# A change to a kernel

A Trainium2 kernel in raw Bass. Each change is traced through the code before it is run; then its result is given, and at the end why.

## The inputs

From the reference program:

~~~python
D_MODEL = 1024
BATCH = 1
SEQ = 512
DEPTH = 1
A_HEADS = 8
A_HEAD_DIM = 64
A_WIDTH = A_HEADS * A_HEAD_DIM
MOBA_BLOCK = 256
MOBA_TOPK = 3
MOBA_QCHUNK = 32
ROPE_THETA = 10000.0
B_HEADS = 4
B_HEAD_DIM = 128
B_WIDTH = B_HEADS * B_HEAD_DIM
MLSTM_CHUNK = 64
CONV_WIDTH = 4
D_FF = ((8 * D_MODEL + 3 * 256 - 1) // (3 * 256)) * 256
NORM_EPS = 1e-6
IN_SIZES = [A_WIDTH, A_WIDTH, A_WIDTH,
            2 * B_WIDTH,
            B_WIDTH, B_WIDTH,
            B_HEADS, B_HEADS,
            D_MODEL, D_MODEL]
IN_WIDTH = sum(IN_SIZES)
IN_SPLITS = [int(s) for s in np.cumsum(IN_SIZES)[:-1]]
CHUNK = 64
QBLK = 128
A_QBLK = CHUNK
HEAD_DIM = 64
A_DIM = A_HEADS * HEAD_DIM
IDX_HEADS = 8
IDX_DIM = 64
TOPK_MAX = 256
B_HEADS_2 = 8
B_DIM = B_HEADS_2 * HEAD_DIM
C_HEADS = 4
C_HEAD_DIM = 128
C_DIM = C_HEADS * C_HEAD_DIM
N_MEM = 256
N_BRANCH = 3
D_FF_2 = ((8 * D_MODEL // 3 + 255) // 256) * 256
REL_BUCKETS = 32
REL_MAX_DIST = 128
EPS = 1e-6
N_IN = sum(SPLIT_SIZES)
def setup_inputs(seed=0):
    out = dict(first_inputs(seed))
    for name, value in second_inputs(seed + 1).items():
        if name != "x":
            out[name + "_2"] = value
    return out
def setup_inputs(seed=0):
    import zlib
    import numpy as np
    out = dict(_drawn_inputs(seed))
    spreads = {}
    factors = {'b_igate': 64.0,
     'mlstm_norm_g': 3.429,
     'b_gate_2': 8.0,
     'g_mem_2': 8.0,
     'g_mix_post_2': 3.449,
     'g_ffn_pre_2': 3.342,
     'g_ffn_post_2': 16.196,
     'rel_bias_2': 4.226}
    for name, (base, spread) in spreads.items():
        noise = np.random.default_rng([zlib.crc32(name.encode()), seed]).standard_normal(out[name].shape)
        drawn = base * np.exp(spread * noise) if base else spread * noise
        out[name] = __import__('jax').numpy.asarray(drawn.astype(out[name].dtype))
    for name, factor in factors.items():
        out[name] = (out[name] * factor).astype(out[name].dtype)
    return out
~~~

## The kernel

This version passes the check below. Parts that the changes do not touch are left out, as marked.

~~~python
from contextlib import ExitStack, contextmanager
import numpy as np
import concourse.bass as bass
from concourse import mybir
from concourse.alu_op_type import AluOpType as ALU
F32 = mybir.dt.float32
F32R = mybir.dt.float32r
BF16 = mybir.dt.bfloat16
ACT = mybir.ActivationFunctionType
AX = mybir.AxisListType
P = 128
T = 512
QT = T // P
DM = 1024
KT = DM // P
MEM = 256
FF = 2816
FT = FF // P
NHA, DA = 8, 64
NHB, DB = 4, 128
# ... lines 21 to 25 left out
DENSE_SCALE = float(np.float32(DB ** -0.5))
IW_SCALE = float(np.float32(NHA ** -0.5))
# ... lines 28 to 35 stand in the diff
FIRST = {}
UNITS = 0
for _name, _n in STAGES:
    FIRST[_name] = UNITS
    UNITS += _n
VEC = {}
# ... lines 42 to 46 left out
NVEC = _c
TAB = {}
# ... lines 49 to 54 left out
KEPT = TAB["perm"]
class Tally:
    def __init__(self, eng, sem):
        self.eng, self.sem, self.base, self.local = eng, sem, 0, 0
    def value(self):
        return self.base + self.local
    def mark(self, ins):
        self.local += 1
        ins.then_inc(self.sem, 1)
    def step(self, ins):
        self.mark(ins)
        self.eng.wait_ge(self.sem, self.value())
# ... lines 67 to 69 left out
def repeat(eng, n, body):
# ... lines 71 to 75 left out
    for (t, per), s in zip(body, starts):
        assert t.local == per, (t.sem, t.local, per)
        t.base, t.local = s + n * per, 0
def build(nc, stream, xT, memT, vecs, tabs, relb, outT):
    with ExitStack() as ctx, ExitStack() as work:
        place = [(nc.sbuf_base + 63) // 64 * 64]
        def at(name, shape, dt, offset):
            return nc.alloc_sbuf_tensor_at(name, shape, dt, offset=offset)
# ... lines 84 to 88 left out
        def sem(name):
            return ctx.enter_context(nc.semaphore(name))
        K = 1024
        w_raw = fixed("w_raw", [P, R, DM], F32)
        w_hi = fixed("w_hi", [P, R, DM], F32R)
        w_lo = fixed("w_lo", [P, R, DM], F32R)
# ... lines 95 to 100 stand in the diff
        kept = fixed("kept", [P, KEPT], F32)
        identb = fixed("identb", [P, P], BF16)
        maska = fixed("maska", [P, P], BF16)
        maskb = fixed("maskb", [P, P], BF16)
        vec = fixed("vec", [P, NVEC], F32)
        small = fixed("small", [P, 16], F32)
# ... lines 107 to 110 left out
        ones = kept[:, TAB["ones"]:TAB["ones"] + P]
        negtri = kept[:, TAB["negtri"]:TAB["negtri"] + P]
        negones = kept[:, TAB["negones"]:TAB["negones"] + P]
        before = kept[:, TAB["before"]:TAB["before"] + P]
        upto = kept[:, TAB["upto"]:TAB["upto"] + P]
# ... lines 116 to 124 stand in the diff
        ya_hi = ar("ya_hi", [P, 4, T], F32R, 0)
        ya_lo = ar("ya_lo", [P, 4, T], F32R, 8)
        qkb = ar("qkb", [P, 8, T], F32, 24)
        yb_hi = ar("yb_hi", [P, 4, T], F32R, 24)
        yb_lo = ar("yb_lo", [P, 4, T], F32R, 32)
        vb = ar("vb", [P, QT, T], F32, 40)
        sob = ar("sob", [P, 4, T], F32, 48)
# ... lines 132 to 165 left out
        bias = ar("bias", [P, NHA, T], F32, 83)
# ... lines 167 to 171 left out
        soft = [st[2], st[3], tmp[4], tmp[5]]
        sums = [tmp[2], tmp[3], ar("sum2", [P, T], F32, 74), ar("sum3", [P, T], F32, 76)]
# ... lines 174 to 182 stand in the diff
        landed = [sem(f"landed{s}") for s in range(R)]
        hi_ready = sem("hi_ready")
        lo_ready = sem("lo_ready")
        w_used = sem("w_used")
        bank_free = [sem(f"bank_free{b}") for b in range(8)]
        loads = {n: sem(f"ld_{n}") for n in ("x", "mem", "vec", "kept", "masks", "rope", "bias_in", "g1", "g2", "bias", "ikdup")}
        dve_step = sem("dve_step")
        act_step = sem("act_step")
        pe_step = sem("pe_step")
        consts = sem("consts")
        nsem = {}
        def named(n):
            if n not in nsem:
# ... lines 196 to 203 stand in the diff
            return named("norm_" + kind), before_it + value
        A_STEPS = [(h, t) for h in range(NHA) for t in range(QT)]
        C_STEPS = [(h, t) for h in range(NHB) for t in range(QT)]
        B_STEPS = [(h, i) for h in range(NHA) for i in reversed(range(QT))]
# ... lines 208 to 210 left out
            return 6 + (h // 2) % 2
        probs = [tmp[0], tmp[1], tmp[4], tmp[5]]
# ... lines 213 to 224 stand in the diff
            sp.dma_start(sin[:], tabs[:, TAB["sin"]:TAB["sin"] + T]).then_inc(loads["rope"], 16)
            sp.dma_start(sel[:], tabs[0:4, TAB["sel"]:TAB["sel"] + T]).then_inc(loads["rope"], 16)
            sp.dma_start(buckets[:], tabs[0:32, TAB["buckets"]:TAB["buckets"] + 640]).then_inc(loads["bias_in"], 16)
            sp.dma_start(relb_in[:], relb).then_inc(loads["bias_in"], 16)
            with sp.Fori(1, UNITS // R) as i:
                for s in range(R):
                    sp.wait_ge(lo_ready, i * R + (s - R + 1))
                    sp.dma_start(w_raw[:, s], stream[bass.ds(i * R + s, 1)].rearrange("a p n -> (a p) n"))\
                      .then_inc(landed[s], 16)
            for t in range(UNITS // R * R, UNITS):
                sp.wait_ge(lo_ready, t - R + 1)
                sp.dma_start(w_raw[:, t % R], stream[t]).then_inc(landed[t % R], 16)
            for k in range(KT):
                sp.wait_ge(named("y_out"), k + 1)
                sp.dma_start(outT[:, k], hT[:, k]).then_inc(out_done, 16)
            sp.wait_ge(out_done, 16 * KT)
# ... lines 241 to 252 left out
        def _(pe):
            uses = [Tally(pe, bank_free[b]) for b in range(8)]
            mine = Tally(pe, pe_step)
            def acquire(b):
                v = uses[b].value()
                if not (isinstance(v, int) and v == 0):
                    pe.wait_ge(bank_free[b], v)
                uses[b].use()
# ... lines 261 to 264 left out
            def tile_unit(t, slot, b, xh, xl, n=T):
                pe.wait_ge(lo_ready, t + 1)
                acquire(b)
                for k in range(KT):
                    c = slice(k * P, k * P + P)
                    m = split_mm(ps[:, b, 0:n], w_hi[:, slot, c], w_lo[:, slot, c], xh[:, k], xl[:, k],
                                 k == 0, k == KT - 1)
                m.then_inc(w_used, 1)
            def two_units(t, xh, xl, n, ready):
                pe.wait_ge(lo_ready, t + 2)
                acquire(0)
                acquire(1)
                for k in range(KT):
                    pe.wait_ge(*(of_norm(*ready, k + 1) if isinstance(ready, tuple) else (ready, k + 1)))
                    c = slice(k * P, k * P + P)
                    for j in range(2):
                        slot = (t + j) % R
                        m = split_mm(ps[:, j, 0:n], w_hi[:, slot, c], w_lo[:, slot, c], xh[:, k], xl[:, k],
                                     k == 0, k == KT - 1)
                        if k == KT - 1:
                            m.then_inc(w_used, 1)
            def quarter(name, q, off=0):
# ... lines 287 to 295 left out
                if q % 4 == 3:
                    m.then_inc(w_used, 1)
            def token_unit(t, j, banks, xh, xl):
# ... lines 299 to 307 left out
                m.then_inc(w_used, 1)
            def up_unit(t, slot, yh, yl, base=2):
# ... lines 310 to 316 left out
                m.then_inc(w_used, 1)
            def tiles(name, n, xh, xl, cols=T, ready=None):
                u = FIRST[name]
                if ready:
                    two_units(u, xh, xl, cols, ready)
                for j in range(2 if ready else 0, n):
                    tile_unit(u + j, (u + j) % R, j % 2, xh, xl, cols)
            def tokens(name, banks, xh, xl):
                for j in range(4):
                    token_unit(FIRST[name] + j, j, banks, xh, xl)
            def tiles_loop(name, n, xh, xl, ready):
# ... lines 328 to 332 left out
                if turns > 1:
                    with repeat(pe, turns - 1, [(uses[0], turn // 2), (uses[1], turn // 2)]) as i:
                        for j in range(turn):
# ... lines 336 to 342 stand in the diff
                    order = [(n, k2) for n in range(4) for k2 in range(2)] if last else \
                        [(n, k2) for k2 in range(2) for n in range(4)]
                    for n, k2 in order:
                        b = banks[n]
                        if first and k2 == 0:
                            acquire(b)
                        c = slice(k2 * T + n * P, k2 * T + n * P + P)
                        m = split_mm(ps[:, b, :], w_hi[:, slot, c], w_lo[:, slot, c], xh(k2), xl(k2),
                                     first and k2 == 0, last and k2 == 1)
                        if last and k2 == 1 and n < 3:
                            m.then_inc(named(name), 1)
                    m.then_inc(w_used, 1)
                def sides(k):
                    return (lambda k2: a_hi[:, k + k2]), (lambda k2: a_lo[:, k + k2])
# ... lines 357 to 362 stand in the diff
                            return lambda k2: side[:, bass.ds(i * (2 * R) + (2 * (1 + j) + k2), 1)]\
                                .rearrange("p a n -> p (a n)")
                        unit(i * R + (u + 1 + j), (u + 1 + j) % R, dyn(a_hi), dyn(a_lo))
# ... lines 366 to 375 stand in the diff
                        pe.wait_ge(bank_free[b], uses[b].value())
            def softmax_attention(name, steps, head_q, head_k, keys, values, extra, out_of, opens, ready, between=None, off=0):
                n = len(steps)
                for s, v in ready:
# ... lines 380 to 412 left out
            def tmp_acc(name):
                return tmp[2][:, 0:MEM] if name == "n_mem" else tmp[2][:, :]
# ... lines 415 to 417 left out
                return lambda h, t: x[64 * (h % 2):64 * (h % 2) + 64, h // 2, t * P:t * P + P]
# ... lines 419 to 438 stand in the diff
            for j in range(4):
                tile_unit(u + j, (u + j) % R, (j + 1) % 2, u_hi, u_lo)
            tokens("va", [2, 3, 4, 5], u_hi, u_lo)
            pe.wait_ge(loads["rope"], 64)
# ... lines 443 to 458 left out
            def mean_square(h):
                pe.wait_ge(named("ml_sq"), h + 1)
                acquire(5)
                pe.matmul(ps[:, 5, :], ones, tmp[1][:, :], start=True, stop=True).then_inc(named("ml_ms"), 1)
# ... lines 463 to 501 left out
            pe.wait_ge(named("yb_done"), 4)
            u = FIRST["up1"]
            for j in range(8):
                yh, yl = (ya_hi, ya_lo) if j % 2 == 0 else (yb_hi, yb_lo)
                up_unit(u + j, (u + j) % R, yh, yl, 2 * (j % 2))
# ... lines 507 to 515 stand in the diff
            pe.wait_ge(named("iwt_done"), 1)
            acquire(6)
            for t in range(QT):
                m = pe.matmul(ps[:, 6, NHA * t:NHA * t + NHA], iwt[:, t * P:t * P + P], ident[0:NHA, 0:NHA],
# ... lines 520 to 522 left out
            pe.wait_ge(loads["ikdup"], 16)
# ... lines 524 to 609 left out
        def _(act):
            own = Tally(act, act_step)
# ... lines 612 to 615 left out
            def feed(t, slot, turn):
                act.wait_ge(landed[slot], 16 * turn + 16)
                if not (isinstance(t, int) and t < R):
                    act.wait_ge(w_used, t - (R - 1))
                act.activation(w_hi[:, slot], w_raw[:, slot], ACT.Copy).then_inc(hi_ready, 1)
            def feed_after(t):
                if t + AHEAD < UNITS:
                    feed(t + AHEAD, (t + AHEAD) % R, (t + AHEAD) // R)
# ... lines 624 to 626 left out
            def norm_act(name, src, n):
                for k in range(KT):
                    square(name, src, n, k)
                root(name, n)
            def square(name, src, n, k):
                if k == 0:
                    own.step(act.activation(tmp[2][:, 0:n], src(k), ACT.Square))
                    act.sem_inc(named("norm_sq"), 1)
                else:
# ... lines 636 to 645 stand in the diff
                    norm_hi_tile(name, dst, n, k)
            def norm_hi_tile(name, dst, n, k):
                act.wait_ge(*of_norm(name, "u", k + 1))
                act.activation(dst[:, k], tmp[4 + k % 2][:, 0:n], ACT.Copy).then_inc(named("norm_hi"), 1)
            def copies(name, n, dst, off=0, scale=1.0, cols=T, func=ACT.Copy):
                for j in range(n):
                    t = FIRST[name] + j
                    feed_after(t)
                    act.wait_ge(w_used, t + 1)
# ... lines 655 to 658 left out
            def token_copies(name, banks, dst):
                for j in range(4):
                    feed_after(FIRST[name] + j)
                act.wait_ge(w_used, FIRST[name] + 4)
# ... lines 663 to 682 left out
            def softmax_act(name, steps, keys, biased, opens_after, yhi, between=None):
                n = len(steps)
                for i in range(n + 5):
# ... lines 686 to 695 left out
                    if i < n:
# ... lines 697 to 699 left out
                        act.activation(probs[c][:, 0:nk], probs[c][:, 0:nk] if biased else ps[:, 2 + i % 2, 0:nk],
                                       ACT.Exp, bias=small[:, c:c + 1], scale=-1.0 if biased else 1.0,
                                       accum_out=small[:, 4 + c:5 + c]).then_inc(named(name + "_p"), 1)
                    s = i - 5
                    if s >= 0 and opens_after(*steps[s]) is not None:
                        y, b = opens_after(*steps[s])
                        act.wait_ge(named(name + "_av"), s + 1)
                        act.activation(yhi[:, y], ps[:, b, :], ACT.Copy).then_inc(named(name + "_yhi"), 1)
            def pair_end(h, t):
                return (h // 2, 6 + (h // 2) % 2) if h % 2 == 1 and t == QT - 1 else None
            def head_end(h, t):
# ... lines 711 to 759 stand in the diff
            own.step(act.activation(rows[:, 0, :], ps[0:4, 0, :], ACT.Copy))
# ... lines 761 to 766 stand in the diff
                if j == 0:
                    act.wait_ge(named("rows_abs"), 1)
                    own.step(act.activation(rows[:, 2, :], rows[:, 2, :], ACT.Exp))
                    act.activation(rows[:, 2, :], rows[:, 2, :], ACT.Ln, bias=1.0).then_inc(named("rows_ln"), 1)
# ... lines 771 to 776 stand in the diff
                feed_after(t)
                act.wait_ge(w_used, t + 1)
                b = (j + 1) % 2
                own.step(act.activation(sob[:, j], ps[:, b, :], ACT.Sigmoid))
# ... lines 781 to 784 left out
            for j in range(8):
                t = FIRST["qa"] + j
                feed_after(t)
                act.wait_ge(w_used, t + 1)
# ... lines 789 to 792 left out
                own.step(act.activation(tmp[j % 2][:, :], ps[:, j % 2, :], ACT.Copy,
                                        scale=DA ** -0.5 if j < 4 else 1.0))
# ... lines 795 to 797 left out
            own.step(act.activation(acol[:, :], ps[:, 2, 0:QT * NHB], ACT.Copy))
# ... lines 799 to 824 stand in the diff
            u = FIRST["up1"]
            for j in range(8):
                feed_after(u + j)
                for g in range(2):
                    k = 2 * (j // 2) + g
                    x = (g1a if j % 2 == 0 else g1b)[k]
                    act.wait_ge(named(("gate1a" if j % 2 == 0 else "gate1b") + "_copied"), k + 1)
                    act.activation(x[:, :], x[:, :], ACT.Sigmoid).then_inc(named("gate1"), 1)
            exponentials()
            def merge_act():
                u = FIRST["up2a"]
                sigmoids()
                for j in range(4):
                    feed_after(u + j)
                    for k in (2 * j, 2 * j + 1):
                        act.wait_ge(named("gate2a_copied"), k + 1)
                        act.activation(g2a[:, k], g2a[:, k], ACT.Sigmoid,
                                       bias=vec[:, VEC["bg"] + k:VEC["bg"] + k + 1]).then_inc(named("gate2a"), 1)
                u = FIRST["merge2"]
                used = Tally(act, named("merge2_gused"))
                with repeat(act, 4, [(own, 4), (used, 4)]) as i:
                    for j, kind in enumerate("ggbggc"):
# ... lines 847 to 850 left out
                        act.wait_ge(w_used, i * 6 + (u + j + 1))
# ... lines 852 to 859 left out
            def out_act(name, norm_name, src):
                u = FIRST[name]
                for j in range(8):
                    feed_after(u + j)
                    act.wait_ge(named(name + "_done"), j + 1)
# ... lines 865 to 870 stand in the diff
                made = named(name + "_e")
                def epilogue(t, j):
                    if j % 2 == 0:
                        act.wait_ge(w_used, t + 1)
                        act.wait_ge(named(name + "_eused"), used.value() + 1)
                        used.use()
                        act.activation(tmp[0][:, :], ps[:, 0, :], ACT.Sigmoid).then_inc(made, 1)
                ffn_e["more"] = [(used, R)]
# ... lines 879 to 887 stand in the diff
                            feed_loop(u + 1, j, i, R)
                    feed_after(u + 10)
                else:
                    for j in range(1, 11):
                        feed_after(u + j)
                for k in range(4 * half, 4 * half + 4):
# ... lines 894 to 905 stand in the diff
            act.dma_start(bias[:, :, :], bass.AP(g_rep.tensor, 127, [[NHA * 640 - 1, P], [640, NHA], [1, T]]))\
               .then_inc(loads["bias"], 16)
# ... lines 908 to 910 left out
            act.wait_ge(w_used, t + 1)
            own.step(act.activation(ik[0:64, :], ps[0:64, 0, :], ACT.Copy))
            act.dma_start(ik[64:128, :], ik[0:64, :]).then_inc(loads["ikdup"], 16)
# ... lines 914 to 921 left out
            def cq_copy(j):
                act.wait_ge(w_used, FIRST["cq"] + j + 1)
# ... lines 924 to 927 left out
            for s, (t, h) in enumerate(I_STEPS):
# ... lines 929 to 935 left out
                own.step(act.activation(tmp[2 + s % 2][:, 0:KEYS[t]], ps[:, 2 + s % 4, 0:KEYS[t]], ACT.Relu,
                                        scale=DA ** -0.5))
# ... lines 938 to 945 left out
            for s in range(n + 3):
                q = s // 4 - 1
                if s % 4 == 1 and 0 <= q < 8:
                    act.wait_ge(w_used, FIRST["aq"] + q + 1)
                    b = (q + 1) % 2
                    own.step(act.activation((aq if q < 4 else ak)[:, q % 4, :], ps[:, b, :], ACT.Copy,
                                            scale=DA ** -0.5 if q < 4 else 1.0))
# ... lines 953 to 956 left out
                if s < n:
# ... lines 958 to 963 left out
                    act.activation(st[1][:, 0:w], st[0][:, 0:w], ACT.Ln, bias=1.0).then_inc(named("sb_ln"), 1)
# ... lines 965 to 974 left out
                if s >= 3:
                    j = s - 3
                    h, i = B_STEPS[j]
                    if h % 2 == 1 and i == 0:
                        act.wait_ge(named("sb_av"), j + 1)
                        act.activation(y2b_hi[:, h // 2], ps[:, pair_bank(h), :], ACT.Copy).then_inc(named("sb_yhi"), 1)
# ... lines 981 to 995 left out
        def _(dve):
            own = Tally(dve, dve_step)
            step = own.step
            def v(name, k):
                return vec[:, VEC[name] + k:VEC[name] + k + 1]
            def add_square(name, n, k):
                dve.wait_ge(*of_norm(name, "sq", k + 1))
                if k == 0:
                    return
                step(dve.tensor_tensor(tmp[2][:, 0:n], tmp[2][:, 0:n], tmp[k % 2][:, 0:n], ALU.add))
                dve.sem_inc(named("norm_add"), 1)
                if k == KT - 1:
                    dve.sem_inc(named("norm_acc"), 1)
            def norm_split(name, gain, src, n, hi, lo):
                dve.wait_ge(*of_norm(name, "rs", 1))
                def low(k):
                    dve.wait_ge(*of_norm(name, "hi", k + 1))
                    step(dve.tensor_tensor(lo[:, k], tmp[4 + k % 2][:, 0:n], hi[:, k].bitcast(F32), ALU.subtract))
                    dve.sem_inc(named("norm_lo"), 1)
                for k in range(KT):
                    step(dve.scalar_tensor_tensor(out=tmp[4 + k % 2][:, 0:n], in0=src(k), scalar=v(gain, k),
                                                  in1=tmp[3][:, 0:n], op0=ALU.mult, op1=ALU.mult))
                    dve.sem_inc(named("norm_u"), 1)
                    if k >= 1:
                        low(k - 1)
                low(KT - 1)
            def filled(name, k, kept_at, off=0):
                dve.wait_ge(w_used, FIRST[name] + k + 1)
# ... lines 1024 to 1026 left out
            def softmax_dve(name, steps, keys, biased, opens_after, yhi, ylo, between=None, kept_at=None, off=0):
                n = len(steps)
                for i in range(n + 6):
                    if between and i % 4 == 1 and 1 < i < n + 4:
                        filled(between, i // 4 - 1, kept_at, off)
                    if i < n:
# ... lines 1033 to 1035 left out
                        src = ps[:, 2 + i % 2, 0:nk]
# ... lines 1037 to 1047 left out
                    if 0 <= s < n:
# ... lines 1049 to 1051 left out
                        dve.tensor_scalar(probs[c][:, 0:nk], probs[c][:, 0:nk], small[:, 9 + c:10 + c], None,
                                          ALU.mult).then_inc(named(name + "_pn"), 1)
# ... lines 1054 to 1063 left out
                return (h, 6 + h % 2) if t == QT - 1 else None
            step(dve.memset(small[:, 8:9], EPS))
# ... lines 1066 to 1075 stand in the diff
            step(dve.tensor_scalar(rows[:, 0, :], rows[:, 0, :], vec[0:4, VEC["bi"]:VEC["bi"] + 1], None, ALU.add))
            step(dve.tensor_scalar(rows[:, 1, :], rows[:, 1, :], vec[0:4, VEC["bf"]:VEC["bf"] + 1], None, ALU.add))
            step(dve.scalar_tensor_tensor(out=rows[:, 2, :], in0=rows[:, 1, :], scalar=-1.0, in1=rows[:, 1, :],
                                          op0=ALU.mult, op1=ALU.min))
            dve.sem_inc(named("rows_abs"), 1)
            step(dve.memset(rows[:, 7, :], 1.0))
            def conv(j):
# ... lines 1083 to 1085 left out
                dve.wait_ge(w_used, t + 1)
# ... lines 1087 to 1115 left out
            dve.wait_ge(loads["rope"], 64)
            for j in range(8):
# ... lines 1118 to 1121 left out
                step(dve.tensor_tensor(tmp[2][:, :], ps[:, 6 + j % 2, :], sin[:, :], ALU.mult))
                dve.sem_inc(bank_free[6 + j % 2], 1)
                step(dve.tensor_tensor(dst, dst, tmp[2][:, :], ALU.add))
# ... lines 1125 to 1130 stand in the diff
                    n = T - i * P
                    step(dve.tensor_scalar(em[i % 2][:, 0:n], ps[:, 7, i * P:T],
                                           acol[:, NHB * i + h:NHB * i + h + 1], 0.0, ALU.add, ALU.min))
                    dve.sem_inc(named("ml_arg"), 1)
                arg(0)
                for i in range(QT):
# ... lines 1137 to 1147 left out
                    if QT * h + i >= 2:
                        dve.wait_ge(named("ml_nd"), QT * h + i - 1)
# ... lines 1150 to 1155 stand in the diff
                step(dve.scalar_tensor_tensor(out=tmp[1][:, :], in0=ps[:, 5, :], scalar=-1.0, in1=tmp[1][:, :],
                                              op0=ALU.mult, op1=ALU.max))
                dve.sem_inc(bank_free[5], 1)
                step(dve.reciprocal(tmp[1][:, :], tmp[1][:, :]))
# ... lines 1160 to 1173 stand in the diff
                step(dve.tensor_scalar(hi, acc, 1.0, None, ALU.mult))
                step(dve.tensor_tensor(lo, acc, hi.bitcast(F32), ALU.subtract))
            for j in range(8):
                dve.wait_ge(w_used, FIRST["up1"] + j + 1)
# ... lines 1178 to 1188 left out
            def merge_dve():
                for j in range(4):
                    dve.wait_ge(w_used, FIRST["up2a"] + j + 1)
# ... lines 1192 to 1197 left out
                made = Tally(dve, named("merge2_ge"))
                dve.sem_inc(named("merge2_gused"), 2)
                with repeat(dve, 4, [(own, 12), (made, 4)]) as i:
                    for br in range(2):
                        made.use()
                        made.use()
                        dve.wait_ge(named("merge2_ge"), made.value())
                        dve.wait_ge(w_used, i * 6 + (u + 3 * br + 3))
# ... lines 1206 to 1216 left out
            for j in range(KT):
                dve.wait_ge(w_used, FIRST["out1"] + j + 1)
# ... lines 1219 to 1225 left out
            def ffn_dve(name):
                u, per = FIRST[name], 2 * R
                made = Tally(dve, named(name + "_e"))
                dve.sem_inc(named(name + "_eused"), 1)
                def pair(t, k):
                    made.use()
                    dve.wait_ge(named(name + "_e"), made.value())
# ... lines 1233 to 1235 left out
                    dve.wait_ge(w_used, t + 2)
# ... lines 1237 to 1248 left out
            def down_ready(name, n):
                if n < 3:
                    dve.wait_ge(named(name), n + 1)
# ... lines 1252 to 1257 stand in the diff
                    down_ready(name, n)
                    step(dve.tensor_tensor(hT[:, k], ps[:, b, :], hT[:, k], ALU.add))
# ... lines 1260 to 1264 left out
            dve.wait_ge(*of_norm("n_fin", "rs", 1))
            for k in range(KT):
                step(dve.scalar_tensor_tensor(out=hT[:, k], in0=hT[:, k], scalar=v("fin", k), in1=tmp[3][:, :],
                                              op0=ALU.mult, op1=ALU.mult))
                dve.sem_inc(named("fin_x"), 1)
# ... lines 1270 to 1275 stand in the diff
                dve.wait_ge(named("ix_r"), s + 1)
# ... lines 1277 to 1302 left out
            for s in range(n + 3):
                if s < n:
# ... lines 1305 to 1310 left out
                    sp = soft[s % 4]
# ... lines 1312 to 1338 left out
            dve.wait_ge(loads["bias"], 16)
            softmax_dve("dsa", A_STEPS, KEYS, True, pair_end, y2a_hi, y2a_lo, "gate2a", lambda k: g2a[:, k])
            merge_dve()
            for j in range(KT):
                dve.wait_ge(w_used, FIRST["out2"] + j + 1)
# ... lines 1344 to 1349 left out
            def post(name, gain, src, signal):
                dve.wait_ge(*of_norm(name, "rs", 1))
# ... lines 1352 to 1388 left out
def weight_stream(a):
# ... lines 1390 to 1393 left out
    def padded(*pieces):
        out, at = [], 0
        for start, piece in pieces:
            out += [np.zeros((DM, start - at), np.float32), piece]
            at = start + piece.shape[1]
# ... lines 1399 to 1403 left out
        "mk": [k_tiles(cols(kv, 0, 512))], "mv": [k_pairs(cols(kv, 512, 512))],
        "gif": [k_tiles(padded((0, cols(w1, 3584, 4)), (32, cols(w1, 3588, 4))))],
        "qkb": [k_tiles(cols(w1, 1536, 1024))], "vb": [k_pairs(cols(w1, 2560, 512))],
        "ob": [k_tiles(cols(w1, 3072, 512))], "va": [k_pairs(cols(w1, 1024, 512))],
        "qa": [k_tiles(cols(w1, 0, 512))], "ka": [k_tiles(cols(w1, 512, 512))],
        "gate1a": [k_tiles(cols(w1, 3592, DM))], "gate1b": [k_tiles(cols(w1, 3592 + DM, DM))],
        "up1": [x[j:j + 1] for j in range(4) for x in (up_tiles(a["w_proj_a"][0]), up_tiles(a["w_proj_b"][0]))],
        "out1": [k_tiles(a["w_out"][0])], "ffn1": [ffn(gu)],
# ... lines 1412 to 1441 left out
def tables():
# ... lines 1443 to 1461 left out
    half = DA // 2
# ... lines 1463 to 1495 left out
~~~

## The check

Each version is built for the chip and then run in the instruction-level simulator with its race detector on. The run must end, and the outputs must be finite and agree with the reference within bounds. A version can fail by a data race, a semaphore race, a deadlock, NaN or inf, wrong values, a read of memory that it has not written, or a refusal by the build. The simulator fills memory that was never written with NaN and refuses most reads of bytes that still belong to an earlier tile. The race detector takes semaphore waits and drains, with what follows from them, as order. Queue order serves between TensorE's matmuls and transposes, except in the row-tile case below; on another engine it does not order a compute instruction's write after an earlier compute instruction's read, whatever the distance. It also counts as data races, when nothing orders them, two engines on one PSUM bank and 32-partition quadrant, reads included; two matmuls from different row tiles of one tiling mode into one bank and quadrant; and two Pool instructions in which different Q7 cores both read or both write the same 16 partitions, the cores being counted from each operand's start partition. A wait on an engine's compute instruction covers its earlier compute instructions. Most reads of SBUF or PSUM bytes last written under another tensor's name are refused, padding included.

## Change 1, to the kernel above

~~~diff
--- before.py
+++ after.py
@@ -28,8 +28,8 @@
 R = 3
 AHEAD = R - 1
 STAGES = [
-    ("mk", 4), ("mv", 4), ("gif", 1), ("qkb", 8), ("vb", 4), ("ob", 4), ("va", 4), ("qa", 4), ("ka", 4),
-    ("gate1a", 8), ("gate1b", 8), ("up1", 8), ("out1", 8), ("ffn1", 44), ("down1a", 11), ("down1b", 11),
+    ("gif", 1), ("qkb", 8), ("vb", 4), ("ob", 4), ("va", 4), ("qa", 4), ("ka", 4),
+    ("gate1a", 8), ("gate1b", 8), ("up1", 8), ("out1", 8), ("ffn1", 44), ("down1a", 11), ("down1b", 11), ("mk", 4), ("mv", 4),
     ("iq", 4), ("ikw", 1), ("cq", 4), ("bv", 4), ("av", 4), ("bq", 4), ("bk", 4), ("aq", 4), ("ak", 4),
     ("gate2a", 8), ("up2a", 4), ("merge2", 24), ("out2", 8), ("ffn2", 44), ("down2a", 11), ("down2b", 11),
 ]
@@ -95,6 +95,7 @@
         u_hi = fixed("u_hi", [P, KT, T], F32R)
         o3 = at("o3", [P, KT, T], F32, place[0] - KT * T * 4)
         u_lo = fixed("u_lo", [P, KT, T], F32R)
+        um_lo = at("um_lo", [P, KT, MEM], F32R, place[0] - KT * MEM * 4)
         hT = fixed("hT", [P, KT, T], F32)
         mk = fixed("mk", [P, NHB, MEM], F32)
         mv = fixed("mv", [P, MEM // P, T], F32)
@@ -116,9 +117,8 @@
         def ar(name, shape, dt, kib):
             return at(name, shape, dt, arena + int(kib * K))
         tmp = [ar(f"tmp{i}", [P, T], F32, 99 + 2 * i) for i in range(6)]
-        um_hi = ar("um_hi", [P, KT, MEM], F32R, 0)
-        um_lo = ar("um_lo", [P, KT, MEM], F32R, 8)
-        mem_in = ar("mem_in", [P, KT, MEM], F32, 16)
+        um_hi = ar("um_hi", [P, KT, MEM], F32R, 88)
+        mem_in = ar("mem_in", [P, KT, MEM], F32, 88)
         qa = ar("qa", [P, 4, T], F32, 0)
         ka = ar("ka", [P, 4, T], F32, 8)
         va = ar("va", [P, QT, T], F32, 16)
@@ -174,9 +174,9 @@
         zero_l = ar("zero_l", [P, P], BF16, 72)
         zero_r = ar("zero_r", [P, T], BF16, 73)
         tab_in = ar("tab_in", [P, 2 * P], F32, 96)
-        buckets = ar("buckets", [32, 640], F32, 60)
-        relb_in = ar("relb_in", [32, NHA], F32, 63)
-        gvals = ar("gvals", [NHA, 640], F32, 64)
+        buckets = ar("buckets", [32, 640], F32, 0)
+        relb_in = ar("relb_in", [32, NHA], F32, 3)
+        gvals = ar("gvals", [NHA, 640], F32, 4)
         ps = ctx.enter_context(nc.psum_tensor("ps", [P, 8, T], F32))
         g_one = nc.dram_tensor("g_one", [NHA * 640], F32, kind="Internal").ap()
         g_rep = nc.dram_tensor("g_rep", [P * NHA * 640], F32, kind="Internal").ap()
@@ -196,8 +196,8 @@
                 nsem[n] = sem(n)
             return nsem[n]
         out_done = sem("out_done")
-        NORMS = ["n_mem", "n_mix", "n_ffn", "n_fin", "n_mix2", "n_post2", "n_ffn2", "n_fpost2"]
-        SPLITS = ["n_mem", "n_mix", "n_ffn", "n_mix2", "n_ffn2"]
+        NORMS = ["n_mix", "n_ffn", "n_mem", "n_fin", "n_mix2", "n_post2", "n_ffn2", "n_fpost2"]
+        SPLITS = ["n_mix", "n_ffn", "n_mem", "n_mix2", "n_ffn2"]
         PER_NORM = {"sq": KT, "add": KT - 1, "acc": 1, "ms": 1, "rs": 1}
         def of_norm(name, kind, value):
             before_it = NORMS.index(name) * PER_NORM[kind] if kind in PER_NORM else SPLITS.index(name) * KT
@@ -213,12 +213,12 @@
         probsT = [tmp[2], tmp[3]]
         @block.sync
         def _(sp):
-            sp.dma_start(mem_in[:], memT).then_inc(loads["mem"], 16)
+            for k in range(0, KT, 2):
+                sp.dma_start(hT[:, k:k + 2], xT[:, k:k + 2]).then_inc(loads["x"], 16)
             sp.dma_start(vec[:], vecs).then_inc(loads["vec"], 16)
             sp.dma_start(kept[:], tabs[:, 0:KEPT]).then_inc(loads["kept"], 16)
             for t in range(R):
                 sp.dma_start(w_raw[:, t], stream[t]).then_inc(landed[t], 16)
-            sp.dma_start(hT[:], xT).then_inc(loads["x"], 16)
             sp.dma_start(tab_in[:], tabs[:, TAB["maska"]:TAB["maska"] + 2 * P]).then_inc(loads["masks"], 16)
             sp.dma_start(perm[:], tabs[:, TAB["perm"]:TAB["perm"] + P]).then_inc(loads["rope"], 16)
             sp.dma_start(cos[:], tabs[:, TAB["cos"]:TAB["cos"] + T]).then_inc(loads["rope"], 16)
@@ -336,7 +336,7 @@
                             tile_unit(i * turn + (u + turn + j), (u + j) % R, j % 2, xh, xl)
                 for j in range(turns * turn, n):
                     tile_unit(u + j, (u + j) % R, j % 2, xh, xl)
-            def down(name, banks, made=None):
+            def down(name, banks, made=None, after_first=None):
                 u = FIRST[name]
                 def unit(t, slot, xh, xl, first=False, last=False):
                     pe.wait_ge(lo_ready, t + 1)
@@ -357,6 +357,8 @@
                 if made:
                     pe.wait_ge(made, FT - 2)
                 unit(u, u % R, *sides(0), first=True)
+                if after_first:
+                    after_first()
                 with pe.Fori(0, 3) as i:
                     for j in range(R):
                         def dyn(side, j=j):
@@ -366,10 +368,10 @@
                 if made:
                     pe.wait_ge(made, FT)
                 unit(u + 10, (u + 10) % R, *sides(20), last=True)
-            def norm(name, n):
-                acquire(2)
+            def norm(name, n, b=2):
+                acquire(b)
                 pe.wait_ge(*of_norm(name, "acc", 1))
-                pe.matmul(ps[:, 2, 0:n], ones, tmp_acc(name), start=True, stop=True).then_inc(named("norm_ms"), 1)
+                pe.matmul(ps[:, b, 0:n], ones, tmp_acc(name), start=True, stop=True).then_inc(named("norm_ms"), 1)
             def settle(banks):
                 for b in banks:
                     if uses[b].value():
@@ -419,20 +421,16 @@
             def hk(x):
                 return lambda h, nk: x[64 * (h % 2):64 * (h % 2) + 64, h // 2, 0:nk]
             pe.wait_ge(loads["kept"], 16)
-            norm("n_mem", MEM)
-            tiles("mk", 4, um_hi, um_lo, MEM, ready=("n_mem", "lo"))
             norm("n_mix", T)
-            tokens("mv", [2, 3], um_hi, um_lo)
+            two_units(FIRST["gif"], u_hi, u_lo, T, ("n_mix", "lo"))
             pe.wait_ge(loads["bias_in"], 32)
             acquire(4)
             acquire(5)
             pe.matmul(ps[0:NHA, 4, 0:320], relb_in[:, :], buckets[:, 0:320], start=True, stop=True)
             pe.matmul(ps[0:NHA, 5, 0:320], relb_in[:, :], buckets[:, 320:640], start=True, stop=True)\
               .then_inc(named("g_ps"), 1)
-            pe.wait_ge(*of_norm("n_mix", "lo", KT))
-            tiles("gif", 1, u_hi, u_lo)
             u = FIRST["qkb"]
-            for j in range(8):
+            for j in range(1, 8):
                 tile_unit(u + j, (u + j) % R, (j + 1) % 2, u_hi, u_lo)
             tokens("vb", [2, 3, 4, 5], u_hi, u_lo)
             u = FIRST["ob"]
@@ -507,9 +505,17 @@
             tiles_loop("out1", 8, m1_hi, m1_lo, ready=named("m1_lo_done"))
             norm("n_ffn", T)
             tiles_loop("ffn1", 44, u_hi, u_lo, ready=("n_ffn", "lo"))
-            down("down1a", [2, 3, 4, 5], named("ffn1_a"))
+            down("down1a", [2, 3, 4, 5], named("ffn1_a"),
+                 lambda: norm("n_mem", MEM, 0))
             down("down1b", [6, 7, 0, 1])
-            norm("n_fin", T)
+            for j in range(4):
+                t = FIRST["mk"] + j
+                if j == 2:
+                    norm("n_fin", T)
+                if j == 0:
+                    pe.wait_ge(*of_norm("n_mem", "lo", KT))
+                tile_unit(t, t % R, 4 + j % 2, um_hi, um_lo, MEM)
+            tokens("mv", [6, 7], um_hi, um_lo)
             norm("n_mix2", T)
             tiles("iq", 4, u_hi, u_lo, ready=("n_mix2", "lo"))
             tiles("ikw", 1, u_hi, u_lo)
@@ -636,10 +642,10 @@
                     if k >= 3:
                         act.wait_ge(*of_norm(name, "add", k - 2))
                     act.activation(tmp[k % 2][:, 0:n], src(k), ACT.Square).then_inc(named("norm_sq"), 1)
-            def root(name, n):
+            def root(name, n, b=2):
                 act.wait_ge(*of_norm(name, "ms", 1))
-                own.step(act.activation(tmp[3][:, 0:n], ps[:, 2, 0:n], ACT.Ln, scale=1.0 / DM, bias=small[:, 8:9]))
-                act.sem_inc(bank_free[2], 1)
+                own.step(act.activation(tmp[3][:, 0:n], ps[:, b, 0:n], ACT.Ln, scale=1.0 / DM, bias=small[:, 8:9]))
+                act.sem_inc(bank_free[b], 1)
                 act.activation(tmp[3][:, 0:n], tmp[3][:, 0:n], ACT.Exp, scale=-0.5).then_inc(named("norm_rs"), 1)
             def norm_hi(name, dst, n):
                 for k in range(KT):
@@ -711,49 +717,20 @@
                 return (h, 6 + h % 2) if t == QT - 1 else None
             exponentials()
             act.wait_ge(named("eps"), 1)
-            for t in range(AHEAD):
-                feed(t, t, 0)
-            act.wait_ge(loads["mem"], 16)
-            norm_act("n_mem", lambda k: mem_in[:, k], MEM)
-            norm_hi("n_mem", um_hi, MEM)
+            for k in range(KT):
+                if k % 2 == 0:
+                    act.wait_ge(loads["x"], 16 * (k // 2) + 16)
+                square("n_mix", lambda k: hT[:, k], T, k)
+                if k == 3:
+                    for t in range(AHEAD):
+                        feed(t, t, 0)
+            root("n_mix", T)
+            norm_hi("n_mix", u_hi, T)
             act.wait_ge(loads["kept"], 16)
             act.wait_ge(loads["masks"], 16)
             act.activation(identb[:, :], ident, ACT.Copy).then_inc(consts, 1)
             act.activation(maska[:, :], tab_in[:, 0:P], ACT.Copy).then_inc(consts, 1)
             act.activation(maskb[:, :], tab_in[:, P:2 * P], ACT.Copy).then_inc(consts, 1)
-            next_square = 0
-            for j in range(4):
-                t = FIRST["mk"] + j
-                feed_after(t)
-                act.wait_ge(w_used, t + 1)
-                own.step(act.activation(mk[:, j, :], ps[:, j % 2, 0:MEM], ACT.Copy))
-                act.sem_inc(bank_free[j % 2], 1)
-                act.sem_inc(named("mk_copied"), 1)
-                if j == 0:
-                    act.wait_ge(loads["x"], 16)
-                    act.wait_ge(named("n_mem_done"), 1)
-                while next_square < min(KT, 3 * j + 2):
-                    square("n_mix", lambda k: hT[:, k], T, next_square)
-                    next_square += 1
-            root("n_mix", T)
-            for j in range(4):
-                feed_after(FIRST["mv"] + j)
-                for k in (2 * j, 2 * j + 1):
-                    norm_hi_tile("n_mix", u_hi, T, k)
-            act.wait_ge(w_used, FIRST["mv"] + 4)
-            for i, b in enumerate((2, 3)):
-                own.step(act.activation(mv[:, i], ps[:, b, :], ACT.Copy))
-                act.sem_inc(bank_free[b], 1)
-                act.sem_inc(named("mv_copied"), 1)
-            act.wait_ge(named("g_ps"), 1)
-            own.step(act.activation(gvals[:, 0:320], ps[0:NHA, 4, 0:320], ACT.Copy))
-            act.sem_inc(bank_free[4], 1)
-            own.step(act.activation(gvals[:, 320:640], ps[0:NHA, 5, 0:320], ACT.Copy))
-            act.sem_inc(bank_free[5], 1)
-            act.dma_start(g_one.rearrange("(h m) -> h m", h=NHA), gvals[:, :]).then_inc(loads["g1"], 16)
-            act.wait_ge(loads["g1"], 16)
-            act.dma_start(g_rep.rearrange("(p m) -> p m", p=P),
-                          g_one.rearrange("(a m) -> a m", a=1).broadcast_to([P, NHA * 640])).then_inc(loads["g2"], 16)
             t = FIRST["gif"]
             feed_after(t)
             act.wait_ge(w_used, t + 1)
@@ -761,6 +738,12 @@
             own.step(act.activation(rows[:, 1, :], ps[32:36, 0, :], ACT.Copy))
             act.sem_inc(bank_free[0], 1)
             act.sem_inc(named("rows_in"), 1)
+            act.wait_ge(named("g_ps"), 1)
+            own.step(act.activation(gvals[:, 0:320], ps[0:NHA, 4, 0:320], ACT.Copy))
+            act.sem_inc(bank_free[4], 1)
+            own.step(act.activation(gvals[:, 320:640], ps[0:NHA, 5, 0:320], ACT.Copy))
+            act.sem_inc(bank_free[5], 1)
+            act.dma_start(g_one.rearrange("(h m) -> h m", h=NHA), gvals[:, :]).then_inc(loads["g1"], 16)
             for j in range(8):
                 t = FIRST["qkb"] + j
                 feed_after(t)
@@ -771,6 +754,9 @@
                     sigmoids()
                 act.wait_ge(named("conv_y"), j + 1)
                 act.activation(tmp[2 + j % 2][:, :], tmp[j % 2][:, :], ACT.Sigmoid).then_inc(named("conv_e"), 1)
+            act.wait_ge(loads["g1"], 16)
+            act.dma_start(g_rep.rearrange("(p m) -> p m", p=P),
+                          g_one.rearrange("(a m) -> a m", a=1).broadcast_to([P, NHA * 640])).then_inc(loads["g2"], 16)
             token_copies("vb", [2, 3, 4, 5], vb)
             for j in range(4):
                 t = FIRST["ob"] + j
@@ -799,26 +785,32 @@
             act.sem_inc(bank_free[2], 1)
             act.sem_inc(named("acol_done"), 1)
             act.wait_ge(named("rope_done"), 8)
+            def head_rms(h):
+                act.wait_ge(named("ml_ms"), h + 1)
+                own.step(act.activation(tmp[3][:, :], ps[:, 5, :], ACT.Ln, scale=1.0 / DB, bias=small[:, 8:9]))
+                act.sem_inc(bank_free[5], 1)
+                act.activation(tmp[3][:, :], tmp[3][:, :], ACT.Exp, scale=-0.5).then_inc(named("ml_rs"), 1)
+            def head_out(h):
+                act.wait_ge(named("ml_y"), h + 1)
+                act.activation(yb_hi[:, h], tmp[5][:, :], ACT.Copy).then_inc(named("yb_hi"), 1)
             for h in range(NHB):
                 act.wait_ge(named("bc_negmt"), h + 1)
-                if h >= 1:
-                    act.wait_ge(named("yb_done"), h)
                 own.step(act.activation(tmp[0][:, :], ps[:, 6, :], ACT.Exp))
                 act.sem_inc(bank_free[6], 1)
                 for i in range(QT):
                     act.wait_ge(named("ml_arg"), QT * h + i + 1)
                     n = T - i * P
                     act.activation(em[i % 2][:, 0:n], em[i % 2][:, 0:n], ACT.Exp).then_inc(named("ml_w"), 1)
+                    if i == 1 and h >= 1:
+                        head_rms(h - 1)
+                    if i == 2 and h >= 1:
+                        head_out(h - 1)
                     if i % 3 == 0:
                         feed_after(FIRST["gate1a"] + 2 * h + i // 3)
                 act.wait_ge(named("ml_h"), h + 1)
                 act.activation(tmp[1][:, :], tmp[2][:, :], ACT.Square).then_inc(named("ml_sq"), 1)
-                act.wait_ge(named("ml_ms"), h + 1)
-                own.step(act.activation(tmp[3][:, :], ps[:, 5, :], ACT.Ln, scale=1.0 / DB, bias=small[:, 8:9]))
-                act.sem_inc(bank_free[5], 1)
-                act.activation(tmp[3][:, :], tmp[3][:, :], ACT.Exp, scale=-0.5).then_inc(named("ml_rs"), 1)
-                act.wait_ge(named("ml_y"), h + 1)
-                act.activation(yb_hi[:, h], tmp[2][:, :], ACT.Copy).then_inc(named("yb_hi"), 1)
+            head_rms(NHB - 1)
+            head_out(NHB - 1)
             act.wait_ge(named("yb_done"), 4)
             softmax_act("moba", A_STEPS, KEYS, False, pair_end, ya_hi, "gate1b")
             sigmoids()
@@ -865,6 +857,7 @@
                     square(norm_name, src, T, j)
             out_act("out1", "n_ffn", lambda k: hT[:, k])
             root("n_ffn", T)
+            act.dma_start(mem_in[:], memT).then_inc(loads["mem"], 16)
             norm_hi("n_ffn", u_hi, T)
             def ffn_act(name):
                 used = Tally(act, named(name + "_a"))
@@ -879,9 +872,14 @@
                 sigmoids()
                 loop_turns(name, 44, epilogue)
                 exponentials()
-            def down_act(name, norm_name, src, half):
+            def memory_split():
+                root("n_mem", MEM, 0)
+                norm_hi("n_mem", um_hi, MEM)
+            def down_act(name, norm_name, src, half, after_first=None):
                 u = FIRST[name]
                 feed_after(u)
+                if after_first:
+                    after_first()
                 if u + 10 + AHEAD < UNITS:
                     with act.Fori(0, 3) as i:
                         for j in range(R):
@@ -894,12 +892,36 @@
                     act.wait_ge(named(norm_name + "_src"), k + 1)
                     square(norm_name, src, T, k)
             ffn_act("ffn1")
-            down_act("down1a", "n_fin", lambda k: hT[:, k], 0)
+            act.wait_ge(loads["mem"], 16)
+            act.wait_ge(named("ffn1_a"), FT)
+            for k in range(KT):
+                square("n_mem", lambda k: mem_in[:, k], MEM, k)
+            down_act("down1a", "n_fin", lambda k: hT[:, k], 0, memory_split)
             down_act("down1b", "n_fin", lambda k: hT[:, k], 1)
+            def mk_copy(j):
+                act.wait_ge(w_used, FIRST["mk"] + j + 1)
+                own.step(act.activation(mk[:, j, :], ps[:, 4 + j % 2, 0:MEM], ACT.Copy))
+                act.sem_inc(bank_free[4 + j % 2], 1)
+                act.sem_inc(named("mk_copied"), 1)
+            feed_after(FIRST["mk"])
+            feed_after(FIRST["mk"] + 1)
             root("n_fin", T)
+            mk_copy(0)
+            mk_copy(1)
             for k in range(KT):
                 act.wait_ge(named("fin_x"), k + 1)
                 square("n_mix2", lambda k: hT[:, k], T, k)
+                if k in (0, 2, 4, 6):
+                    feed_after(FIRST["mk"] + 2 + k // 2)
+                if k in (3, 5):
+                    mk_copy(2 + (k - 3) // 2)
+            for j in (2, 3):
+                feed_after(FIRST["mv"] + j)
+            act.wait_ge(w_used, FIRST["mv"] + 4)
+            for i in range(2):
+                own.step(act.activation(mv[:, i], ps[:, 6 + i, :], ACT.Copy))
+                act.sem_inc(bank_free[6 + i], 1)
+                act.sem_inc(named("mv_copied"), 1)
             root("n_mix2", T)
             norm_hi("n_mix2", u_hi, T)
             act.wait_ge(loads["g2"], 16)
@@ -1066,10 +1088,6 @@
             dve.sem_inc(named("eps"), 1)
             dve.wait_ge(loads["vec"], 16)
             for k in range(KT):
-                add_square("n_mem", MEM, k)
-            norm_split("n_mem", "mem", lambda k: mem_in[:, k], MEM, um_hi, um_lo)
-            dve.sem_inc(named("n_mem_done"), 1)
-            for k in range(KT):
                 add_square("n_mix", T, k)
             norm_split("n_mix", "mix", lambda k: hT[:, k], T, u_hi, u_lo)
             dve.wait_ge(named("rows_in"), 1)
@@ -1125,6 +1143,16 @@
                 dve.sem_inc(named("rope_done"), 1)
             dve.wait_ge(named("acol_done"), 1)
             dve.wait_ge(named("sob_done"), 4)
+            def head_y(h):
+                dve.wait_ge(named("ml_rs"), h + 1)
+                step(dve.scalar_tensor_tensor(out=tmp[4][:, :], in0=tmp[2][:, :], scalar=v("mg", h), in1=tmp[3][:, :],
+                                              op0=ALU.mult, op1=ALU.mult))
+                step(dve.tensor_tensor(tmp[5][:, :], tmp[4][:, :], sob[:, h, :], ALU.mult))
+                dve.sem_inc(named("ml_y"), 1)
+            def head_low(h):
+                dve.wait_ge(named("yb_hi"), h + 1)
+                step(dve.tensor_tensor(yb_lo[:, h], tmp[5][:, :], yb_hi[:, h].bitcast(F32), ALU.subtract))
+                dve.sem_inc(named("yb_done"), 1)
             for h in range(NHB):
                 dve.wait_ge(named("bc_negm"), h + 1)
                 def arg(i):
@@ -1150,6 +1178,10 @@
                     step(dve.tensor_tensor(em[2 + i % 2][:, 0:n], ps[:, 2 + i % 2, 0:n], w[:, 0:n], ALU.mult))
                     dve.sem_inc(bank_free[2 + i % 2], 1)
                     dve.sem_inc(named("ml_sc"), 1)
+                    if i == 1 and h >= 1:
+                        head_y(h - 1)
+                    if i == 2 and h >= 1:
+                        head_low(h - 1)
                 dve.wait_ge(named("ml_nd"), QT * (h + 1))
                 filled("gate1a", 2 * h, lambda k: g1a[k][:, :])
                 step(dve.tensor_tensor(tmp[1][:, :], ps[:, 5, :], tmp[0][:, :], ALU.max))
@@ -1160,14 +1192,8 @@
                 step(dve.tensor_tensor(tmp[2][:, :], ps[:, 4, :], tmp[1][:, :], ALU.mult))
                 dve.sem_inc(bank_free[4], 1)
                 dve.sem_inc(named("ml_h"), 1)
-                dve.wait_ge(named("ml_rs"), h + 1)
-                step(dve.scalar_tensor_tensor(out=tmp[4][:, :], in0=tmp[2][:, :], scalar=v("mg", h), in1=tmp[3][:, :],
-                                              op0=ALU.mult, op1=ALU.mult))
-                step(dve.tensor_tensor(tmp[2][:, :], tmp[4][:, :], sob[:, h, :], ALU.mult))
-                dve.sem_inc(named("ml_y"), 1)
-                dve.wait_ge(named("yb_hi"), h + 1)
-                step(dve.tensor_tensor(yb_lo[:, h], tmp[2][:, :], yb_hi[:, h].bitcast(F32), ALU.subtract))
-                dve.sem_inc(named("yb_done"), 1)
+            head_y(NHB - 1)
+            head_low(NHB - 1)
             filled("gate1a", 7, lambda k: g1a[k][:, :])
             softmax_dve("moba", A_STEPS, KEYS, False, pair_end, ya_hi, ya_lo, "gate1b", lambda k: g1b[k][:, :])
             def split_up(acc, hi, lo):
@@ -1252,6 +1278,9 @@
                 else:
                     dve.wait_ge(w_used, FIRST[name] + 11)
             ffn_dve("ffn1")
+            for k in range(KT):
+                add_square("n_mem", MEM, k)
+            norm_split("n_mem", "mem", lambda k: mem_in[:, k], MEM, um_hi, um_lo)
             for half, (name, banks) in enumerate((("down1a", [2, 3, 4, 5]), ("down1b", [6, 7, 0, 1]))):
                 for n, b in enumerate(banks):
                     k = 4 * half + n
@@ -1270,6 +1299,7 @@
                 if k >= 1:
                     add_square("n_mix2", T, k - 1)
             add_square("n_mix2", T, KT - 1)
+            dve.wait_ge(w_used, FIRST["mv"] + 4)
             norm_split("n_mix2", "mix2", lambda k: hT[:, k], T, u_hi, u_lo)
             dve.wait_ge(named("iws_done"), 1)
             for s, (t, h) in enumerate(I_STEPS):
~~~

### Trace

**Step 1. The diff by hunk.**
- `STAGES`: `gif` is unit 0 and `qkb` starts at 1. `mk`, `mv` follow `down1b`.
- `um_lo`: last 8 KiB of `u_lo`. `um_hi` and `mem_in`: both at arena 88 KiB. `buckets`, `relb_in`, `gvals`: arena 0, 3, 4 KiB.
- `NORMS`, `SPLITS`: `n_mem` is third.
- SP: `hT` arrives in four DMAs, all on `loads["x"]`.
- PE: `down` gets `after_first`, `norm` a bank; `two_units` opens; `mk` on banks 4 and 5, `mv` on 6 and 7.
- ACT: `root` takes a bank; opening, g copies, deferred mLSTM tails, `mem_in` DMA, `memory_split`, `mk_copy`.
- DVE: `head_y`, `head_low`, moved `n_mem` split, a `w_used` wait before the `n_mix2` split.

**Step 2. Unit counts.** `two_units(FIRST["gif"], ...)` takes units 0 and 1, slots 0 and 1, banks 0 and 1, and waits `lo_ready` 2. ACT feeds both at k = 3 of the squares. Unit 1 is qkb tile 0; the old rule `(j + 1) % 2` puts it in bank 1, which agrees. Tile 1 goes to bank 0 after `act.sem_inc(bank_free[0], 1)`. The stages from `gif` to `down1b` shift by 8 units, but printed slots are computed `% R`. The total is unchanged, so the SP reload loop still fits.

**Step 3. The split load of `hT`.** For k = 0, 2, 4, 6 SP issues `hT[:, k:k + 2]` with `.then_inc(loads["x"], 16)`, with no wait between. ACT waits `16 * (k // 2) + 16`, so 16, 32, 48, 64, and squares two tiles after each. Is the value 16 tied to the first DMA? The other three are in flight on the same semaphore. The Trainium skill's DMA page says completion is not FIFO per issuing engine, and that with two DMAs in flight sharing a semaphore the count can be filled by the later one's engine completions. Each transfer has 128 partitions, hence 16 engines, each of which may run ahead into the second DMA. The wait for 16 can pass with tiles 0 and 1 not fully landed; 32 and 48 have the same defect. Only 64 is the full total. The passing code waits on `loads["rope"]` only at 64 and on `bias_in` only at 32, both totals, and gives each weight slot its own `landed`. Nothing in ACT before `square(..., 0)` separates the increments. This stays open as a real fault: a wait that different increments can meet.

**Step 4. g tables at arena 0.** PE reads `buckets` after `bias_in` 32. ACT copies `gvals` after `g_ps`, DMAs it out, and waits `g1` after the qkb loop. `qa` at 0..8 KiB is written by rope, after ACT's later qa copies, so after `g1`. Most of DVE's conv lines are left out. `g_rep` is waited by `g2` before the bias DMA.

**Step 5. mLSTM tails.** The removed wait is `yb_done` h at the head's start. It protected `tmp[0]`; ACT has already waited `ml_h`, which follows DVE's read of `tmp[0]`. `tmp[1]`: DVE rewrites it at the end of head h, after `head_y(h - 1)` waited `ml_rs`, so PE's mean square has read it. `tmp[2]` is rewritten after `head_y` too. `tmp[5]`: `head_low` waits `yb_hi` before the next `head_y`. `tmp[3]`: ACT's next `head_rms` follows the next `ml_h`.
Does it deadlock at h = 1? ACT does exp 0 and exp 1, then `head_rms(0)`, freeing bank 5. DVE at i = 1 waits `ml_nd` 4, all of head 0, then `ml_rs` 1. DVE at i = 2 waits `ml_nd` 5, which can need bank 5, now free. ACT at i = 2 waits `ml_y` 1, given at DVE's i = 1. No cycle is visible. The middle PE lines and the address of `em` are left out.

**Step 6. `mem_in`, `um_hi`.** Each is 8 × 256 × 4 = 8192 bytes, at 88..96 KiB. The DMA follows `root("n_ffn")`, hence all of out1's matmuls and DVE work. ACT squares wait `loads["mem"]` 16 and `ffn1_a` 22. ACT writes `um_hi[k]` over `mem_in[k]` after `norm_u` k + 1, when DVE has read tile k; ACT's own earlier square is ordered through `norm_sq` and DVE. `hi[:, k]` is read under the name `um_hi`, which wrote it.

**Step 7. `um_lo` over `u_lo`.** DVE writes it after `ffn_dve`, whose pairs wait `w_used` `t + 2`, so the last ffn1 matmul has finished. PE reads it in `mk` and `mv`; the `n_mix2` split waits `w_used` for `FIRST["mv"] + 4` before writing `u_lo`. That wait closes the reuse.

**Step 8. `n_mem` in down1a.** PE runs unit u, then `acquire(0)` and the n_mem norm. ACT has squared before `feed_after(u)`, and DVE adds after `ffn_dve`. ACT's root frees bank 0, later acquired by down1b. Units u + 1 and u + 2 are fed; no cycle. `tmp[2]` is next written by n_fin's first square, after root waited `ms`.

**Step 9. `mk`, `mv`.** Feeds: the two before root give mk+2 and mk+3; k = 0, 2, 4, 6 give mk+4 to mk+7; the last two give mk+8 and mk+9. At k = 2 the feed waits `w_used` mk + 3, so mk2 must end; its bank 4 was freed by `mk_copy(0)`. At k = 4 mk3 needs bank 5, freed by `mk_copy(1)`. At k = 6 mv0 needs down1b's banks 6 and 7, which DVE drained before the final norm. The last feed waits mv + 3, without needing a copy. All can proceed.

**Step 10. Weighing.** Steps 2 and 4 to 9 show no certain fault in the printed lines. Step 3 is met first, at ACT's opening square: `loads["x"]` carries four unordered increments of 16 while 16, 32 and 48 are waited on. It also leaves the read of `hT` unordered, but the root is the semaphore, so a semaphore race is the expected report, ahead of a data race. The remaining doubt is whether the detector takes transfers from one queue as completing in order.

Verdict before the run: it fails with a semaphore race (chance of passing: 36 in 100).

### Result

The version failed with a semaphore race.

~~~text
SemaphoreRace: Activation (I-6492) waits for semaphore $114 ld_x >= 16, which can be met by SP (I-153) (incremented it to 16) and also by SP (I-156) (incremented it to 64): on hardware the wait may pass after either.
~~~

## Trying a fix

Step 3 found this fault. Activation's wait `ld_x >= 16` is the one at k = 0; SP I-153 is the first `hT` load, and I-156 the fourth, whose increment can stand in for it. Each of the four loads needs its own semaphore, waited on at its full 16.

~~~diff
--- before.py
+++ after.py
@@ -186,5 +186,5 @@
         w_used = sem("w_used")
         bank_free = [sem(f"bank_free{b}") for b in range(8)]
-        loads = {n: sem(f"ld_{n}") for n in ("x", "mem", "vec", "kept", "masks", "rope", "bias_in", "g1", "g2", "bias", "ikdup")}
+        loads = {n: sem(f"ld_{n}") for n in ("x0", "x2", "x4", "x6", "mem", "vec", "kept", "masks", "rope", "bias_in", "g1", "g2", "bias", "ikdup")}
         dve_step = sem("dve_step")
         act_step = sem("act_step")
@@ -215,5 +215,5 @@
         def _(sp):
             for k in range(0, KT, 2):
-                sp.dma_start(hT[:, k:k + 2], xT[:, k:k + 2]).then_inc(loads["x"], 16)
+                sp.dma_start(hT[:, k:k + 2], xT[:, k:k + 2]).then_inc(loads[f"x{k}"], 16)
             sp.dma_start(vec[:], vecs).then_inc(loads["vec"], 16)
             sp.dma_start(kept[:], tabs[:, 0:KEPT]).then_inc(loads["kept"], 16)
@@ -720,5 +720,5 @@
             for k in range(KT):
                 if k % 2 == 0:
-                    act.wait_ge(loads["x"], 16 * (k // 2) + 16)
+                    act.wait_ge(loads[f"x{k}"], 16)
                 square("n_mix", lambda k: hT[:, k], T, k)
                 if k == 3:
~~~

Each wait now counts the only increment its semaphore ever gets, so no other load can satisfy it, and the squares of two tiles follow exactly their own transfer. The printed shared waits on `rope`, `bias_in` and `out_done` take full totals. Three more semaphores are allocated, which should fit. The first fault may have hidden another one in the reused arena or in the deferred mLSTM tails, whose middle lines are left out; a pass is still the likelier end. Chance of passing: 73 in 100.

The patched version passed the check.

The run confirms that four semaphores, each waited on at 16, cure the fault, and no second fault appears; the patched version was not run on a chip. Each pair of squares still follows its own load, so nothing of the change is given up, and only three semaphores are added. That each load needs its own semaphore is too strict, though: a wait on SP until each load has landed, before it issues the next, would order the increments as well, but the loads would then no longer be in flight together.

## Why change 1 failed

The deciding rule comes from the message and from the Trainium skill's DMA page: a DMA's count is made of separate engine completions, and a later DMA in flight on the same semaphore can fill it first. On a chip `square("n_mix", ...)` could therefore read parts of `hT` that have not landed (not run on a chip). Before the change a single DMA fed `loads["x"]`, and ACT waited for its full 16.

The trace in hindsight. The verdict was right, and step 3 decided it. The result settles the doubt in step 10 about transfers from one queue: the check does not take their increments as fixed in order. The unordered read of `hT` that step 10 adds has the same cause, and the patched version lacks it. Steps 4, 5 and 7 rest in part on left-out lines, as to the conv, the address of `em` and the ffn1 pairs. The patched version keeps that code and passed, which is in line with those closings in the simulator.

To carry over. When one load is split into several DMAs so that its reader can start early, check that every partial wait has a semaphore of its own, or that the later DMAs are issued only after that wait has passed or the DMAs it counts have landed; on a shared semaphore, with the DMAs in flight together, only the full total shows that the data has landed.
